# Landing semaphores of the expert-row gathers: one shared ring indexed by issue order in place of one semaphore per buffer slot

A Trainium2 kernel in raw Bass, reviewed for correctness before it was run.

## The reference

~~~python
import math
import jax, jax.numpy as jnp
from jax import lax
import numpy as np
D_MODEL = 1024
BATCH = 1
SEQ = 256
DEPTH = 2
N_META = 16
EPS = 1e-6
MASK_VALUE = -1e30
SWA_HEADS = 8
SWA_KV_HEADS = 2
SWA_HEAD_DIM = 64
SWA_WINDOW = 128
SWA_BLOCK = 128
MLA_HEADS = 8
MLA_Q_LORA = 384
MLA_KV_LORA = 256
MLA_NOPE_DIM = 64
MLA_ROPE_DIM = 32
MLA_V_DIM = 64
MLA_QUERY_BLOCK = 128
ROPE_THETA = 10000.0
ATTN_ALIGN = 128
ATTN_SPLITS = (SWA_HEADS * SWA_HEAD_DIM, SWA_KV_HEADS * SWA_HEAD_DIM, SWA_KV_HEADS * SWA_HEAD_DIM,
               MLA_Q_LORA, MLA_KV_LORA, MLA_ROPE_DIM)
ATTN_IN = sum(ATTN_SPLITS)
ATTN_MIX = SWA_HEADS * SWA_HEAD_DIM + MLA_HEADS * MLA_V_DIM
GLA_HEADS = 4
GLA_KEY_DIM = D_MODEL // 2
GLA_VALUE_DIM = D_MODEL
GLA_HEAD_K = GLA_KEY_DIM // GLA_HEADS
GLA_HEAD_V = GLA_VALUE_DIM // GLA_HEADS
GLA_GATE_RANK = 16
GLA_GATE_TAU = 16.0
GLA_CHUNK = 64
GLA_SPLITS = (GLA_KEY_DIM, GLA_KEY_DIM, GLA_VALUE_DIM, GLA_VALUE_DIM, GLA_GATE_RANK)
GLA_IN = sum(GLA_SPLITS)
PEER_N_KEYS = 128
PEER_EXPERTS = PEER_N_KEYS ** 2
PEER_HEADS = 8
PEER_TOPK = 16
PEER_KEY_DIM = 128
PEER_TOKEN_BLOCK = 256
N_ATTN_LAYERS = (DEPTH + 1) // 2
N_GLA_LAYERS = DEPTH // 2
kernel_name = "hybrid_swa_mla_gla_peer_meta"
def rmsnorm(x, g):
    xf = x.astype(jnp.float32)
    y = xf * lax.rsqrt(jnp.mean(xf * xf, axis=-1, keepdims=True) + EPS)
    return (y * g.astype(jnp.float32)).astype(x.dtype)
def split_cols(t, sizes):
    idx = [int(v) for v in np.cumsum(sizes)[:-1]]
    return jnp.split(t, idx, axis=-1)
def rope_tables(n, offset):
    pos = (jnp.arange(n) - offset).astype(jnp.float32)
    inv = ROPE_THETA ** (-jnp.arange(0, MLA_ROPE_DIM, 2, dtype=jnp.float32) / MLA_ROPE_DIM)
    ang = pos[:, None] * inv[None, :]
    return jnp.cos(ang), jnp.sin(ang)
def apply_rope(x, cos, sin):
    xf = x.astype(jnp.float32)
    x1, x2 = jnp.split(xf, 2, axis=-1)
    return jnp.concatenate([x1 * cos - x2 * sin, x2 * cos + x1 * sin], axis=-1).astype(x.dtype)
def swa_sink_attention(q, k, v, sinks, valid):
    B, Lp, Hq, d = q.shape
    nb = Lp // SWA_BLOCK
    G = Hq // SWA_KV_HEADS
    qb = q.reshape(B, nb, SWA_BLOCK, SWA_KV_HEADS, G, d)
    def with_prev(t):
        tb = t.reshape(t.shape[0], nb, SWA_BLOCK, *t.shape[2:])
        prev = jnp.concatenate([jnp.zeros_like(tb[:, :1]), tb[:, :-1]], axis=1)
        return jnp.concatenate([prev, tb], axis=2)
    kb = with_prev(k)
    vb = with_prev(v)
    validb = with_prev(valid[None])[0]
    q_idx = jnp.arange(SWA_BLOCK) + SWA_BLOCK
    k_idx = jnp.arange(2 * SWA_BLOCK)
    diff = q_idx[:, None] - k_idx[None, :]
    band = (diff >= 0) & (diff < SWA_WINDOW)
    mask = band[None] & validb[:, None, :]
    s = jnp.einsum('bnqhgd,bnkhd->bnhgqk', qb, kb).astype(jnp.float32) * (d ** -0.5)
    s = jnp.where(mask[None, :, None, None], s, MASK_VALUE)
    sink = jnp.broadcast_to(sinks.reshape(SWA_KV_HEADS, G).astype(jnp.float32)[None, None, :, :, None, None],
                            s.shape[:-1] + (1,))
    p = jax.nn.softmax(jnp.concatenate([s, sink], axis=-1), axis=-1)[..., :-1]
    o = jnp.einsum('bnhgqk,bnkhd->bnqhgd', p.astype(v.dtype), vb)
    return o.reshape(B, Lp, Hq * d)
def mla_attention(q_nope, q_rope, k_nope, k_rope, v, valid):
    B, Lp, H, _ = q_nope.shape
    nb = Lp // MLA_QUERY_BLOCK
    scale = (MLA_NOPE_DIM + MLA_ROPE_DIM) ** -0.5
    k_idx = jnp.arange(Lp)
    def block(i):
        start = i * MLA_QUERY_BLOCK
        qn = lax.dynamic_slice_in_dim(q_nope, start, MLA_QUERY_BLOCK, axis=1)
        qr = lax.dynamic_slice_in_dim(q_rope, start, MLA_QUERY_BLOCK, axis=1)
        s = (jnp.einsum('bqhd,bkhd->bhqk', qn, k_nope)
             + jnp.einsum('bqhd,bkd->bhqk', qr, k_rope)).astype(jnp.float32) * scale
        q_idx = start + jnp.arange(MLA_QUERY_BLOCK)
        mask = (k_idx[None, :] <= q_idx[:, None]) & valid[None, :]
        s = jnp.where(mask, s, MASK_VALUE)
        p = jax.nn.softmax(s, axis=-1).astype(v.dtype)
        return jnp.einsum('bhqk,bkhd->bqhd', p, v)
    o = lax.map(block, jnp.arange(nb))
    return jnp.transpose(o, (1, 0, 2, 3, 4)).reshape(B, Lp, H * MLA_V_DIM)
def attn_mixer(h, w_in, q_norm, w_uq, kv_norm, w_ukv, sinks, w_out):
    B, L, D = h.shape
    pad = (-L) % ATTN_ALIGN
    Lp = L + pad
    proj = jnp.pad(h @ w_in, ((0, 0), (pad, 0), (0, 0)))
    qa, ka, va, cq, ckv, kr = split_cols(proj, ATTN_SPLITS)
    valid = jnp.arange(Lp) >= pad
    o_a = swa_sink_attention(qa.reshape(B, Lp, SWA_HEADS, SWA_HEAD_DIM),
                             ka.reshape(B, Lp, SWA_KV_HEADS, SWA_HEAD_DIM),
                             va.reshape(B, Lp, SWA_KV_HEADS, SWA_HEAD_DIM), sinks, valid)
    qh = (rmsnorm(cq, q_norm) @ w_uq).reshape(B, Lp, MLA_HEADS, MLA_NOPE_DIM + MLA_ROPE_DIM)
    q_nope, q_rope = qh[..., :MLA_NOPE_DIM], qh[..., MLA_NOPE_DIM:]
    kvh = (rmsnorm(ckv, kv_norm) @ w_ukv).reshape(B, Lp, MLA_HEADS, MLA_NOPE_DIM + MLA_V_DIM)
    k_nope, v_b = kvh[..., :MLA_NOPE_DIM], kvh[..., MLA_NOPE_DIM:]
    cos, sin = rope_tables(Lp, pad)
    q_rope = apply_rope(q_rope, cos[:, None, :], sin[:, None, :])
    k_rope = apply_rope(kr, cos, sin)
    o_b = mla_attention(q_nope, q_rope, k_nope, k_rope, v_b, valid)
    o = jnp.concatenate([o_a, o_b], axis=-1)[:, pad:]
    return o @ w_out
def gla_mixer(h, w_in, w_gate, b_gate, out_norm, w_out):
    B, L, D = h.shape
    C = GLA_CHUNK
    pad = (-L) % C
    Lp = L + pad
    nc = Lp // C
    proj = jnp.pad(h @ w_in, ((0, 0), (pad, 0), (0, 0)))
    q, k, v, r, g1 = split_cols(proj, GLA_SPLITS)
    valid = (jnp.arange(Lp) >= pad).astype(jnp.float32)[None, :, None]
    log_a = jax.nn.log_sigmoid((g1 @ w_gate + b_gate).astype(jnp.float32)) / GLA_GATE_TAU
    qf = (q.astype(jnp.float32) * GLA_HEAD_K ** -0.5).reshape(B, nc, C, GLA_HEADS, GLA_HEAD_K)
    kf = (k.astype(jnp.float32) * valid).reshape(B, nc, C, GLA_HEADS, GLA_HEAD_K)
    vf = (v.astype(jnp.float32) * valid).reshape(B, nc, C, GLA_HEADS, GLA_HEAD_V)
    bcum = jnp.cumsum(log_a.reshape(B, nc, C, GLA_HEADS, GLA_HEAD_K), axis=2)
    q_dec = qf * jnp.exp(bcum)
    k_dec = kf * jnp.exp(-bcum)
    k_end = kf * jnp.exp(bcum[:, :, -1:] - bcum)
    chunk_decay = jnp.exp(bcum[:, :, -1])
    tri = jnp.tril(jnp.ones((C, C), dtype=bool))
    a = jnp.einsum('bnqhd,bnkhd->bnhqk', q_dec, k_dec)
    a = jnp.where(tri, a, 0.0)
    o_intra = jnp.einsum('bnhqk,bnkhe->bnqhe', a, vf)
    def step(state, inp):
        qd, ke, vc, dec = inp
        o = jnp.einsum('bqhd,bhde->bqhe', qd, state)
        state = dec[..., None] * state + jnp.einsum('bkhd,bkhe->bhde', ke, vc)
        return state, o
    state0 = jnp.zeros((B, GLA_HEADS, GLA_HEAD_K, GLA_HEAD_V), jnp.float32)
    xs = (jnp.moveaxis(q_dec, 1, 0), jnp.moveaxis(k_end, 1, 0),
          jnp.moveaxis(vf, 1, 0), jnp.moveaxis(chunk_decay, 1, 0))
    _, o_inter = lax.scan(step, state0, xs)
    o = (o_intra + jnp.moveaxis(o_inter, 0, 1)).reshape(B, Lp, GLA_HEADS, GLA_HEAD_V)
    o = rmsnorm(o, out_norm)
    rg = jax.nn.silu(r.astype(jnp.float32)).reshape(B, Lp, GLA_HEADS, GLA_HEAD_V)
    o = (o * rg).reshape(B, Lp, GLA_VALUE_DIM)[:, pad:].astype(h.dtype)
    return o @ w_out
def peer_ffn(h, w_query, sub_keys, expert_u, expert_v):
    B, L, D = h.shape
    T = B * L
    tb = PEER_TOKEN_BLOCK
    n_blocks = -(-T // tb)
    flat = jnp.pad(h.reshape(T, D), ((0, n_blocks * tb - T), (0, 0))).reshape(n_blocks, tb, D)
    k = PEER_TOPK
    def block(xb):
        q = (xb @ w_query).reshape(tb, PEER_HEADS, 2, PEER_KEY_DIM // 2)
        s = jnp.einsum('thpd,pnd->thpn', q, sub_keys).astype(jnp.float32)
        top_s, top_i = lax.top_k(s, k)
        cand_s = top_s[:, :, 0, :, None] + top_s[:, :, 1, None, :]
        cand_i = top_i[:, :, 0, :, None] * PEER_N_KEYS + top_i[:, :, 1, None, :]
        best_s, best_j = lax.top_k(cand_s.reshape(tb, PEER_HEADS, k * k), k)
        idx = jnp.take_along_axis(cand_i.reshape(tb, PEER_HEADS, k * k), best_j, axis=-1)
        gate = jax.nn.softmax(best_s, axis=-1)
        u = expert_u[idx]
        act = jax.nn.gelu(jnp.einsum('thkd,td->thk', u, xb).astype(jnp.float32))
        w = (gate * act).astype(xb.dtype)
        return jnp.einsum('thk,thkd->td', w, expert_v[idx])
    out = lax.map(block, flat).reshape(n_blocks * tb, D)[:T]
    return out.reshape(B, L, D)
def setup_inputs(seed: int = 0) -> dict:
    key = jax.random.key(seed)
    ks = jax.random.split(key, 22)
    def nrm(i, shape, scale):
        return jax.random.normal(ks[i], shape, jnp.float32) * scale
    NA, NG = N_ATTN_LAYERS, N_GLA_LAYERS
    return {
        "x": nrm(0, (BATCH, SEQ, D_MODEL), 1.0),
        "meta_tokens": nrm(1, (N_META, D_MODEL), 1.0),
        "attn_norm": 1.0 + nrm(2, (NA, D_MODEL), 0.02),
        "attn_w_in": nrm(3, (NA, D_MODEL, ATTN_IN), D_MODEL ** -0.5),
        "mla_q_norm": 1.0 + nrm(4, (NA, MLA_Q_LORA), 0.02),
        "mla_w_uq": nrm(5, (NA, MLA_Q_LORA, MLA_HEADS * (MLA_NOPE_DIM + MLA_ROPE_DIM)), MLA_Q_LORA ** -0.5),
        "mla_kv_norm": 1.0 + nrm(6, (NA, MLA_KV_LORA), 0.02),
        "mla_w_ukv": nrm(7, (NA, MLA_KV_LORA, MLA_HEADS * (MLA_NOPE_DIM + MLA_V_DIM)), MLA_KV_LORA ** -0.5),
        "swa_sinks": nrm(8, (NA, SWA_HEADS), 0.5),
        "attn_w_out": nrm(9, (NA, ATTN_MIX, D_MODEL), ATTN_MIX ** -0.5),
        "gla_norm": 1.0 + nrm(10, (NG, D_MODEL), 0.02),
        "gla_w_in": nrm(11, (NG, D_MODEL, GLA_IN), D_MODEL ** -0.5),
        "gla_w_gate": nrm(12, (NG, GLA_GATE_RANK, GLA_KEY_DIM), GLA_GATE_RANK ** -0.5),
        "gla_b_gate": nrm(13, (NG, GLA_KEY_DIM), 0.1),
        "gla_out_norm": 1.0 + nrm(14, (NG, GLA_HEAD_V), 0.02),
        "gla_w_out": nrm(15, (NG, GLA_VALUE_DIM, D_MODEL), GLA_VALUE_DIM ** -0.5),
        "ffn_norm": 1.0 + nrm(16, (DEPTH, D_MODEL), 0.02),
        "peer_w_query": nrm(17, (DEPTH, D_MODEL, PEER_HEADS * PEER_KEY_DIM), D_MODEL ** -0.5),
        "peer_sub_keys": nrm(18, (DEPTH, 2, PEER_N_KEYS, PEER_KEY_DIM // 2), (PEER_KEY_DIM // 2) ** -0.5),
        "peer_u": nrm(19, (DEPTH, PEER_EXPERTS, D_MODEL), D_MODEL ** -0.5),
        "peer_v": nrm(20, (DEPTH, PEER_EXPERTS, D_MODEL), (PEER_HEADS * PEER_TOPK) ** -0.5),
        "final_norm": 1.0 + nrm(21, (D_MODEL,), 0.02),
    }
def reference(x, meta_tokens, attn_norm, attn_w_in, mla_q_norm, mla_w_uq, mla_kv_norm, mla_w_ukv,
              swa_sinks, attn_w_out, gla_norm, gla_w_in, gla_w_gate, gla_b_gate, gla_out_norm, gla_w_out,
              ffn_norm, peer_w_query, peer_sub_keys, peer_u, peer_v, final_norm):
    B = x.shape[0]
    meta = jnp.broadcast_to(meta_tokens.astype(x.dtype)[None], (B, N_META, x.shape[-1]))
    h = jnp.concatenate([meta, x], axis=1)
    for layer in range(DEPTH):
        i = layer // 2
        if layer % 2 == 0:
            h = h + attn_mixer(rmsnorm(h, attn_norm[i]), attn_w_in[i], mla_q_norm[i], mla_w_uq[i],
                               mla_kv_norm[i], mla_w_ukv[i], swa_sinks[i], attn_w_out[i])
        else:
            h = h + gla_mixer(rmsnorm(h, gla_norm[i]), gla_w_in[i], gla_w_gate[i], gla_b_gate[i],
                              gla_out_norm[i], gla_w_out[i])
        h = h + peer_ffn(rmsnorm(h, ffn_norm[layer]), peer_w_query[layer], peer_sub_keys[layer],
                         peer_u[layer], peer_v[layer])
    return rmsnorm(h, final_norm)[:, N_META:]
_drawn_inputs = setup_inputs
def setup_inputs(seed=0):
    import zlib
    import numpy as np
    out = dict(_drawn_inputs(seed))
    spreads = {}
    factors = {'attn_norm': 5.688,
     'mla_q_norm': 8.0,
     'mla_kv_norm': 8.0,
     'swa_sinks': 64.0,
     'gla_norm': 2.686,
     'gla_out_norm': 19.144,
     'ffn_norm': 31.117,
     'final_norm': 7.555}
    for name, (base, spread) in spreads.items():
        noise = np.random.default_rng([zlib.crc32(name.encode()), seed]).standard_normal(out[name].shape)
        drawn = base * np.exp(spread * noise) if base else spread * noise
        out[name] = __import__('jax').numpy.asarray(drawn.astype(out[name].dtype))
    for name, factor in factors.items():
        out[name] = (out[name] * factor).astype(out[name].dtype)
    return out
~~~

## The kernel before

This version passed the check below.

Parts that the change does not touch are left out, as marked.

~~~python
import numpy as np
import concourse.bass as bass
from concourse import mybir
from contextlib import ExitStack
F32 = mybir.dt.float32
U32 = mybir.dt.uint32
ALU = mybir.AluOpType
ACT = mybir.ActivationFunctionType
AX = mybir.AxisListType.X
P = 128
D = 1024
KC = D // P
N_META, SEQ = 16, 256
NB = 3
ROWS = NB * P
PAD = ROWS - N_META - SEQ
LIVE = ROWS - PAD
EPS = 1e-6
NEG = -1e30
HEADS = 16
HALF = HEADS // 2
HD = 64
QD = 96
ROPE = 16
Q_LORA, KV_LORA = 384, 256
WINDOW = 128
GH, GK, GV = 4, 128, 256
GKD, GVD, RANK = GH * GK, GH * GV, 16
TAU = 16.0
CHUNK = 64
TOPK, N_KEYS, PH = 16, 128, 8
EXPERTS = N_KEYS * N_KEYS
U_RING, V_RING = 7, 10
WSLOTS = 2
GATHERED = [(0, 0, 0)] + [(layer, b, x) for layer in range(2) for b in (1, 2) for x in range(PH)]
TILES = len(GATHERED)
SHARE = (1, 5, 9)
LEAD = 4
ADD_BEHIND = LEAD + 2
GAIN_PART = 32
HEAD_GROUPS = ((0,), (1, 2, 3), (4, 5, 6, 7))
CONST_PARTS = [("ident", P), ("pick", P), ("place", P), ("iota", TOPK), ("tri", P), ("after", P),
               ("chunks", 2), ("neghalf", 8), ("cos", NB * ROPE), ("sin", NB * ROPE), ("mask_swa", 432), ("mask_mla", 432)]
CONST_AT = {}
_at = 0
for _n, _w in CONST_PARTS:
    CONST_AT[_n] = (_at, _w)
    _at += _w
CONST_COLS = _at
LIVE_CONSTS = CONST_AT["cos"][0]
SCORE_AT = {2: (0, 272), 0: (272, 16), 1: (288, 144)}
SCORES = 432
LIVE_AT = (0, N_META, N_META + P)
def constants():
    c = np.zeros((P, CONST_COLS), np.float32)
    def put(name, a):
        at, w = CONST_AT[name]
        c[:, at:at + w] = a.reshape(P, w)
    i = np.arange(P)
    put("ident", np.eye(P, dtype=np.float32))
    put("pick", (PAD + i[None] // PH == i[:, None]).astype(np.float32))
    put("place", (PAD + i[:, None] // PH == i[None]).astype(np.float32))
    put("iota", np.broadcast_to(np.arange(TOPK, dtype=np.float32), (P, TOPK)))
    same = i[:, None] // CHUNK == i[None] // CHUNK
    put("tri", (same & (i[:, None] <= i[None])).astype(np.float32))
    put("after", (same & (i[:, None] > i[None])).astype(np.float32))
    put("chunks", (i[:, None] // CHUNK == np.arange(2)[None]).astype(np.float32))
    put("neghalf", np.full((P, 8), -0.5, np.float32))
    inv = np.float32(10000.0) ** (-np.arange(0, 2 * ROPE, 2, dtype=np.float32) / np.float32(2 * ROPE))
    pos = np.stack([i + at for at in LIVE_AT], axis=1).astype(np.float32)
    ang = (pos[:, :, None] * inv[None, None]).astype(np.float32)
    put("cos", np.cos(ang))
    put("sin", np.sin(ang))
    for name, window in (("mask_swa", WINDOW), ("mask_mla", ROWS)):
        m = np.zeros((P, SCORES), np.float32)
        for b, (at, w) in SCORE_AT.items():
            q, k = (LIVE_AT[b] + i)[:, None], np.arange(w)[None]
            m[:, at:at + w] = np.where(((k <= q) & (q - k < window)) | ((b == 0) & (i[:, None] >= N_META)), 0.0, NEG)
        put(name, m)
    return c
class Steps:
    def __init__(self, eng, sem):
        self.eng, self.sem, self.n = eng, sem, 0
    def did(self, ins):
        ins.then_inc(self.sem, 1)
        self.n += 1
    def settle(self):
        self.eng.wait_ge(self.sem, self.n)
    def chain(self, ins):
        self.did(ins)
        self.settle()
def gain_units(n):
    return [("gain", n, i) for i in range(2)]
def query_group(x):
    return next(n for n, heads in enumerate(HEAD_GROUPS) if x in heads)
def early_gla_units(b):
    return [("tr_gla", b, i) for i in range(2)] + [("g1T", b), ("la", b), ("after", b)]
def gla_units(full, rest):
    return (
        [("tr_gla", full, i) for i in range(2)] + [("g1T", full), ("gk", full)] + [("gk", b) for b in rest]
        + [("la", full), ("gq", full), ("gv", full, 0), ("after", full), ("cum", full), ("decay", full), ("tr_qd", full), ("tr_kd", full)]
        + [("gv", b, 0) for b in rest] + [("att", full), ("gv", full, 1)] + [("gv", b, 1) for b in rest] + [("gr", full, 0)]
        + [("st", b, i) for b in rest for i in range(2)] + [("u0", full, i) for i in range(2)]
        + [("o", full, i) for i in range(2)] + [("gr", full, 1)] + [("u1", full, i) for i in range(2)]
        + gain_units(3 if full == 1 else 5) + [("tr_go", full, i) for i in range(2)] + [("go", full, i) for i in range(2)]
        + [("tr_ffn1", full, i) for i in range(2)] + [("pq1", full, n) for n in range(len(HEAD_GROUPS))]
        + gain_units(4 if full == 1 else 6))
def gla_weights(full, rest):
    last = rest[-1] if rest else full
    return [(("gk", full), ("gk", last)), (("gq", full), ("gq", full)), (("gv0", full), ("gv", last, 0)),
            (("gv1", full), ("gv", last, 1)), (("gr0", full), ("gr", full, 0)), (("gr1", full), ("gr", full, 1)),
            (("gla_out0", full), ("go", full, 0)), (("gla_out1", full), ("go", full, 1)),
            (("wq1_0", full), ("pq1", full, 1)), (("wq1_1", full), ("pq1", full, 2))]
META_UNITS = [("tr_meta", 0), ("tr_meta", 1), ("pq_rows", 0), ("pq_rows", 1), ("pq_T",)]
def query_units(b):
    return [("tr_ffn0", b, i) for i in range(2)] + (gain_units(2) if b == 2 else []) + [("pq0", b, n) for n in range(len(HEAD_GROUPS))]
UNITS = (
    gain_units(0) + [("tr_attn", b, i) for b in range(NB) for i in range(2)] + [(n, b) for n in ("mid", "low", "qa") for b in range(NB)]
    + [(n, b, i) for n in ("tr_low", "uq", "ukv") for b in range(NB) for i in range(2)] + [("sk", 0), ("sk", 1)]
    + [("tr_o", 0, 0), ("tr_o", 0, 1), ("ao", 0, 0), ("ao", 0, 1)] + gain_units(1) + [("tr_o", b, i) for b in (1, 2) for i in range(2)]
    + META_UNITS + [("ao", 1, 0), ("ao", 1, 1)] + query_units(1)
    + [("ao", 2, 0), ("ao", 2, 1)] + query_units(2)
    + early_gla_units(0) + gla_units(1, [0]) + gla_units(2, []))
UNIT_AT = {u: n for n, u in enumerate(UNITS)}
assert len(UNIT_AT) == len(UNITS)
WEIGHTS = [("in_mid", ("mid", 2)), ("in_low", ("low", 2)), ("in_qa", ("qa", 2)), ("uq", ("uq", 2, 1)), ("ukv", ("ukv", 2, 1)),
           ("attn_out0", ("ao", 2, 0)), ("attn_out1", ("ao", 2, 1))]
WEIGHTS += gla_weights(1, [0]) + gla_weights(2, [])
GROUP_AT = {g: n for n, (g, _) in enumerate(WEIGHTS)}
UNIT_BANKS = (5, 6, 7)
def build(nc, io):
    ctx = ExitStack()
    with ctx:
        def sb(name, shape, dt=F32):
            return ctx.enter_context(nc.sbuf_tensor(name, shape, dt))
        def sem(name):
            return ctx.enter_context(nc.semaphore(name))
# ... lines 138 to 144 left out
        wring = sb("wring", [P, WSLOTS, KC * 512])
        arena = sb("arena", [P, (U_RING + V_RING) * D + TOPK * P])
        gws = sb("gws", [P, 10128])
        small = sb("small", [P, 64])
# ... lines 149 to 152 left out
        def part(t, at, *shape):
            n = int(np.prod(shape))
            ap = t[:, at:at + n]
            if len(shape) == 1:
                return ap
            names = "abcd"[:len(shape)]
            return ap.rearrange(f"p ({' '.join(names)}) -> p {' '.join(names)}", **dict(zip(names, shape)))
        def const(name):
            at, w = CONST_AT[name]
            return con[:, at:at + w]
        ident = const("ident")
        bank = ctx.enter_context(nc.psum_tensor("bank", [P, 8 * 512], F32))
# ... lines 165 to 167 left out
        def take(*shape):
            nonlocal at
            ap = part(arena, at, *shape)
            at += int(np.prod(shape))
            return ap
        v_all = take(NB, HEADS, HD)
        low = take(NB, Q_LORA + KV_LORA + 2 * ROPE)
# ... lines 175 to 184 left out
        rt = take(4 * NB * HALF * ROPE)
        assert at <= (U_RING + V_RING) * D + TOPK * P, at
        wq0 = part(gws, 0, 2, KC, 512)
        q_rows = part(gws, 2 * KC * 512, D)
# ... lines 189 to 194 left out
        def acst(name):
            a, w = CONST_AT[name]
            return acon[:, a - LIVE_CONSTS:a - LIVE_CONSTS + w]
        urow = part(arena, 0, U_RING, D)
        vrow = part(arena, U_RING * D, V_RING, D)
        wdiag = part(arena, (U_RING + V_RING) * D, TOPK, P)
        top = sb("top", [P, 2, TOPK])
        top_i = sb("top_i", [P, 2, TOPK], U32)
# ... lines 203 to 212 left out
        picked = sb("picked", [P, 2, TOPK])
        idx = sb("idx", [P, 4, TOPK], U32)
        dots = sb("dots", [P, 2, TOPK])
        gl = sb("gl", [P, TOPK])
# ... lines 217 to 223 left out
        def gtake(*shape):
            nonlocal gat
            ap = part(gws, gat, *shape)
            gat += int(np.prod(shape))
            return ap
        gq = gtake(GKD)
        gk = gtake(2, GKD)
# ... lines 231 to 250 left out
        wq0_in = sem("wq0_in")
        w_in = [sem(f"w_in{i}") for i in range(WSLOTS)]
        filled = [sem(f"filled{i}") for i in UNIT_BANKS]
        emptied = [sem(f"emptied{i}") for i in UNIT_BANKS]
        d_step = sem("d_step")
        norm_ms = sem("norm_ms")
        norm_rs = sem("norm_rs")
        hn_ready = sem("hn_ready")
        low_ready = sem("low_ready")
        heads_ready = sem("heads_ready")
        staged = sem("staged")
        transposed = sem("transposed")
        qT_ready = sem("qT_ready")
        kT_ready = sem("kT_ready")
        scored = sem("scored")
        masked = sem("masked")
        nm_ready = sem("nm_ready")
        probs_ready = sem("probs_ready")
        p_transposed = sem("p_transposed")
        pt_low = sem("pt_low")
        pt_high = sem("pt_high")
        pv_done = sem("pv_done")
        o_taken = sem("o_taken")
        minus_abs = sem("minus_abs")
        gate_exp1 = sem("gate_exp1")
        state1_ready = sem("state1_ready")
        gate_log = sem("gate_log")
        decay_ready = sem("decay_ready")
        kd_ready = sem("kd_ready")
        kend_ready = sem("kend_ready")
        silu_tanh = sem("silu_tanh")
        og_ready = sem("og_ready")
        den_ready = sem("den_ready")
        u_in = [sem(f"u_in{i}") for i in range(U_RING)]
        v_in = [sem(f"v_in{i}") for i in range(V_RING)]
        u_used = sem("u_used")
        v_mixed = sem("v_mixed")
        v_added = sem("v_added")
        idx_ready = sem("idx_ready")
        go = {e: sem(f"go_{e}") for e in ("pool", "act", "dve", "pe")}
        rows_zero = sem("rows_zero")
        sk_zero = sem("sk_zero")
        x_ready = sem("x_ready")
        scores_ready = sem("scores_ready")
        scores_taken = sem("scores_taken")
        best_ready = sem("best_ready")
        gate_exp = sem("gate_exp")
        dots_ready = sem("dots_ready")
        gelu_ready = sem("gelu_ready")
        wgt_ready = sem("wgt_ready")
        diag_ready = sem("diag_ready")
        y_added = sem("y_added")
        out_done = sem("out_done")
        def at_least(eng, semaphore, n):
            if not (isinstance(n, int) and n <= 0):
                eng.wait_ge(semaphore, n)
        def pipeline(eng, head_step):
            head_step(0, 0, 0, (0, 1, 2))
            for latent in range(2):
                with eng.Fori(3 * latent, 3 * latent + 3) as j:
                    head_step(2 * j + 1, 1, latent)
                    head_step(2 * j + 2, 0, latent)
            head_step(HEADS - 3, 1, 1)
            head_step(HEADS - 2, 0, 1, (-1, 0, 1))
            head_step(HEADS - 1, 1, 1, (-1, 0))
            head_step(HEADS, 0, 1, (-1,))
        KEY_BLOCKS = [(2, 1), (2, 2), (1, 1)]
        def live_parts(b):
            return P if b else N_META
        def unit_bank(u):
            return UNIT_BANKS[UNIT_AT[u] % 3]
        def wait_filled(eng, u):
            n = UNIT_AT[u]
            eng.wait_ge(filled[n % 3], n // 3 + 1)
        def wait_emptied(eng, u):
            n = UNIT_AT[u]
            eng.wait_ge(emptied[n % 3], n // 3 + 1)
        def is_emptied(ins, u):
            ins.then_inc(emptied[UNIT_AT[u] % 3], 1)
        PASSES = {1: [0, 1], 2: [2]}
        def place_of(b, full):
            return int(b != full)
        def nth_gate(b):
            return b + 1
        FIRST = {1: 10, 2: 18}
        OUT_NORM = {1: 8, 2: 11}
        EARLY = 4
        TENSOR_AT = ((7, 11, 12, 15), (1, 2, 5, 9), (2, 3, 8, 9, 12), (0, 4, 6, 10, 12), (2, 6, 10), (0, 3, 12), (0, 5, 9, 12))
        VECTOR_AT = ((5, 10), (8, 12), (4, 14), (12,), (3, 6, 10), (10, 12), ())
        SCALAR_AT = ((3,), (0, 2, 3), (0, 2), (0, 1, 2), (0, 1, 2), (0,), (0, 1), (0,))
        EARLY_TENSOR_AT = ((7, 11), (1, 9))
        EARLY_VECTOR_AT = ((5, 10), (8, 12))
        EARLY_SCALAR_AT = ((3,), (0, 2), (0,))
        def mixer_turn(i):
            for b, first in FIRST.items():
                if 0 <= i - first < len(SCALAR_AT):
                    return b, i - first
            return None, 0
        def by_vector(g):
            return SHARE if mixer_turn(g + 1)[0] and mixer_turn(g + 1)[1] < len(TENSOR_AT) else ()
        def by_tensor(g):
            return [k for k in range(TOPK) if k not in by_vector(g)]
        MIXED, ADDED = [0], [0]
        for g in range(TILES):
            MIXED.append(MIXED[-1] + len(by_tensor(g)))
            ADDED.append(ADDED[-1] + len(by_vector(g)))
        def wait_second_used(eng, g, k):
            if k in by_vector(g):
                eng.wait_ge(v_added, ADDED[g] + by_vector(g).index(k) + 1)
            else:
                eng.wait_ge(v_mixed, MIXED[g] + by_tensor(g).index(k) + 1)
        def u_slot(g, k):
            return (TOPK * g + k) % U_RING
        def v_slot(g, k):
            return (TOPK * g + k) % V_RING
        def wait_landed(eng, kind, g, k):
            landed, ring = ((u_in, U_RING), (v_in, V_RING))[kind]
            n = TOPK * g + k
            eng.wait_ge(landed[n % ring], 16 * (n // ring + 1))
        block = ctx.enter_context(nc.Block())
        GAIN_ROW = (0, 4, 2, 6, 2, 6, 8)
        NORMS = [(0, b) for b in range(3)] + [(1, b) for b in range(3)] + [(2, 0), (2, 1), (3, 1), (4, 2), (5, 2), (6, 1), (6, 2)]
        def wait_normed(eng, n, b):
            eng.wait_ge(hn_ready, NORMS.index((n, b)) + 1)
        @block.sync
        def _(sp):
            sp.dma_start(h[PAD:P, 0, :], io["meta_tokens"]).then_inc(x_in, 16)
            sp.dma_start(h[:, 1:3, :], io["x"].rearrange("a (b p) d -> p (a b) d", p=P)).then_inc(x_in, 16)
            sp.dma_start(ident, io["consts"][:, 0:P]).then_inc(rows_in, 16)
            for r, source in ((0, io["attn_norm"]), (2, io["gla_norm"]), (4, io["ffn_norm"]), (8, io["final_norm"])):
                sp.dma_start(gain_rows[r:r + 2 * source.shape[0], :], source.rearrange("l (i c) -> (l i) c", i=2)).then_inc(rows_in, 16)
            sp.dma_start(con[:, P:], io["consts"][:, P:LIVE_CONSTS]).then_inc(con_in, 16)
            sources = {
                "in_qa": (io["attn_w_in"][0, :, 0:512], KC), "in_mid": (io["attn_w_in"][0, :, 512:1024], KC),
                "in_low": (io["attn_w_in"][0, :, 1024:1440], KC),
                "uq": (io["mla_w_uq"][0], Q_LORA // P), "ukv": (io["mla_w_ukv"][0], KV_LORA // P),
            }
            for i in range(2):
                c = slice(512 * i, 512 * i + 512)
                sources[f"attn_out{i}"] = (io["attn_w_out"][0, :, c], KC)
                for full in PASSES:
                    sources[f"gla_out{i}", full] = (io["gla_w_out"][0, :, c], KC)
                    sources[f"wq1_{i}", full] = (io["peer_w_query"][1, :, c], KC)
                    sources[f"gv{i}", full] = (io["gla_w_in"][0, :, 1024 + 512 * i:1536 + 512 * i], KC)
                    sources[f"gr{i}", full] = (io["gla_w_in"][0, :, 2048 + 512 * i:2560 + 512 * i], KC)
                    sources[("gq", "gk")[i], full] = (io["gla_w_in"][0, :, c], KC)
            def load_group(n):
                if n >= WSLOTS:
                    wait_filled(sp, WEIGHTS[n - WSLOTS][1])
                src, kc = sources[WEIGHTS[n][0]]
                w = src.shape[1]
                sp.dma_start(part(wring[:, n % WSLOTS, :], 0, kc, w),
                             src.rearrange("(k p) n -> p k n", p=P)).then_inc(w_in[n % WSLOTS], 16)
            load_group(0)
            sp.dma_start(acon, io["consts"][:, LIVE_CONSTS:CONST_COLS]).then_inc(small_in, 16)
            sp.dma_start(low_gain[:, 0:Q_LORA], io["mla_q_norm"].broadcast_to([P, Q_LORA])).then_inc(small_in, 16)
            sp.dma_start(low_gain[:, Q_LORA:], io["mla_kv_norm"].broadcast_to([P, KV_LORA])).then_inc(small_in, 16)
            sp.dma_start(sink[:, 0:HALF], io["swa_sinks"].broadcast_to([P, HALF])).then_inc(small_in, 16)
            for layer in range(2):
                sp.dma_start(cand[:, P * layer:P * layer + P].rearrange("n (s d) -> n s d", s=2),
                             io["peer_sub_keys"][layer].rearrange("s n d -> n s d")).then_inc(small_in, 16)
            load_group(1)
            sp.dma_start(g1w[:, :, :], io["gla_w_in"][0, :, 3072:3088].rearrange("(k p) n -> p k n", p=P)).then_inc(small_in, 16)
            sp.dma_start(wgate[0:RANK, :], io["gla_w_gate"][0]).then_inc(small_in, 16)
            sp.dma_start(wgate[RANK:RANK + 1, :], io["gla_b_gate"]).then_inc(small_in, 16)
            sp.dma_start(onorm[:, :], io["gla_out_norm"].broadcast_to([P, GV])).then_inc(small_in, 16)
            for n in range(2, len(WEIGHTS)):
                name = WEIGHTS[n][0]
                load_group(n)
                if name == "attn_out1":
                    sp.wait_ge(staged, 2 * HEADS)
                    for i in range(2):
                        sp.dma_start(wq0[:, i], io["peer_w_query"][0, :, 512 * i:512 * i + 512].rearrange("(k p) n -> p k n", p=P))\
                            .then_inc(wq0_in, 16)
            for i in range(2):
                wait_normed(sp, 6, i + 1)
                sp.dma_start(io["out"][0, P * i:P * i + P, :], hn[:, i + 1, :]).then_inc(out_done, 16)
            sp.wait_ge(out_done, 32)
        @block.gpsimd
        def _(pool):
            n_root = [0]
            def root(ap_in, ap_out, w):
                n_root[0] += 1
                pool.wait_ge(norm_ms, n_root[0])
                nc.gpsimd.tensor_tensor(ap_out, ap_in, const("neghalf")[:, 0:w], ALU.pow).then_inc(norm_rs, 1)
            for t in (low[:, 0], q_all[:, 0], k_all[:, 0], q_all[:, 1:3, 0:HALF, HD:QD], k_all[:, 1:3, 0:HALF, HD:QD]):
                nc.gpsimd.memset(t, 0.0).then_inc(rows_zero, 1)
            pool.wait_ge(con_in, 16)
            root(small[:, 0:3], small[:, 3:6], 3)
            root(small[:, 6:12], small[:, 12:18], 6)
            def stage(hh, par):
                pool.wait_ge(transposed, hh + 1)
                pool.sem_inc(go["pool"], 1)
                nc.gpsimd.tensor_copy(q_stage[:, par], q_all[:, :, hh, :]).then_inc(staged, 1)
                nc.gpsimd.tensor_copy(k_stage[:, par], k_all[:, :, hh, :]).then_inc(staged, 1)
            for kind in range(2):
                pool.wait_ge(heads_ready, kind + 1)
                with pool.Fori(kind * HALF // 2, kind * HALF // 2 + HALF // 2) as j:
                    for par in range(2):
                        stage(2 * j + par, par)
            root(small[:, 0:1], small[:, 3:4], 1)
            def gather(kind, g, k):
                layer = GATHERED[g][0]
                n = TOPK * g + k
                if kind == 0:
                    at_least(pool, u_used, n - U_RING + 1)
                elif n >= V_RING:
                    wait_second_used(pool, (n - V_RING) // TOPK, (n - V_RING) % TOPK)
                table, ring, landed = ((io["peer_u"], urow, u_in), (io["peer_v"], vrow, v_in))[kind]
                slot = n % (U_RING, V_RING)[kind]
                nc.gpsimd.indirect_dma_start(
                    out=ring[:, slot, :], out_offset=None, in_=table.rearrange("l e d -> (l e) d"),
                    in_offset=bass.IndirectOffsetOnAxis(ap=idx[:, g % 4, k:k + 1], axis=0)).then_inc(landed[slot], 16)
            def chosen(g):
                pool.wait_ge(idx_ready, g + 1)
            def small_root(b):
                root(small[:, b:b + 1], small[:, 3 + b:4 + b], 1)
            chosen(0)
            for k in range(U_RING):
                gather(0, 0, k)
            small_root(1)
            for k in range(U_RING, TOPK):
                gather(0, 0, k)
            for k in range(8):
                gather(1, 0, k)
            chosen(1)
            for k in range(TOPK):
                gather(0, 1, k)
                if k < 8:
                    gather(1, 0, k + 8)
            for i in range(2, TILES + 1):
                full, turn = mixer_turn(i)
                if i < TILES:
                    chosen(i)
                for k in range(TOPK):
                    if i < TILES:
                        gather(0, i, k)
                    if k >= LEAD:
                        gather(1, i - 1, k - LEAD)
                    elif i > 2:
                        gather(1, i - 2, TOPK - LEAD + k)
                    if k == 13 and i in (2, EARLY, 26):
                        small_root({2: 2, EARLY: 0, 26: 1}[i])
                    if k == 13 and full and turn == 0 or k == 15 and full and turn == 5:
                        small_root(full)
                    if k == 11 and full and turn == 4:
                        root(gms[:, 0:4], gms[:, 4:8], 4)
            for k in range(TOPK - LEAD, TOPK):
                gather(1, TILES - 1, k)
            small_root(2)
        @block.tensor
        def _(pe):
# ... lines 503 to 511 left out
            def transposes(u, sources, width=P, parts=P):
                b = begin(u)
                for i, src in enumerate(sources):
                    last = nc.tensor.transpose(bank[0:width, b * 512 + i * parts:b * 512 + (i + 1) * parts], src, ident[0:parts, 0:parts])
                end(last, u)
# ... lines 517 to 538 left out
            def spread_gains(n):
                for i in range(2):
                    u = begin(("gain", n, i))
                    row = GAIN_PART + GAIN_ROW[n] + i
                    pick_row = ident[GAIN_PART:GAIN_PART + 10, row:row + 1].broadcast_to([10, P])
                    end(nc.tensor.matmul(bk(u), pick_row, gain_rows[0:10, :], start=True, stop=True), ("gain", n, i))
            pe.wait_ge(rows_in, 80)
# ... lines 546 to 557 left out
            for b in range(NB):
                for half, cs in enumerate((range(0, 4), range(4, 5))):
                    n = live_parts(b)
                    transposes(("tr_low", b, half), [low[0:n, b, c * P:c * P + P] for c in cs], parts=n)
# ... lines 562 to 568 left out
            def transpose_qk(hh, par):
# ... lines 570 to 572 left out
                pe.sem_inc(go["pe"], 1)
                for i, st in enumerate((q_stage, k_stage)):
                    for b in range(NB):
                        n, a = live_parts(b), i * 512 + LIVE_AT[b]
# ... lines 577 to 588 left out
            def transpose_probs(hh, par):
# ... lines 590 to 592 left out
                pe.sem_inc(go["pe"], 1)
                for at, (b, kb) in enumerate(KEY_BLOCKS):
                    a = SCORE_AT[b][0] + LIVE_AT[kb]
                    last = nc.tensor.transpose(bk(4, at * P, at * P + P), prob[:, par, a:a + P], ident)
# ... lines 597 to 600 left out
            def head_values(hh):
# ... lines 602 to 605 left out
                for b in range(NB):
                    for kb in range(b + 1):
                        n = live_parts(kb)
                        at = KEY_BLOCKS.index((b, kb)) if kb else b
                        last = nc.tensor.matmul(bk(6, b * HD, b * HD + HD), probT[0:n, int(kb == 0), at * P:at * P + P],
                                                v_all[0:n, kb, hh, :], start=(kb == 0), stop=(kb == b))
# ... lines 612 to 663 left out
            def queries(layer, b, n):
# ... lines 665 to 667 left out
                u = begin((f"pq{layer}", b, n))
                for at, x in enumerate(HEAD_GROUPS[n]):
                    w = part(weights((f"wq1_{x // 4}", b)), 0, KC, 512) if layer else wq0[:, x // 4]
                    for k in range(KC):
                        last = nc.tensor.matmul(bk(u, at * P, at * P + P), w[:, k, (x % 4) * P:(x % 4) * P + P],
                                                hT[:, k, b * P:b * P + P], start=(k == 0), stop=(k == KC - 1))
                end(last, (f"pq{layer}", b, n))
            def scores(g):
# ... lines 676 to 678 left out
                at_least(pe, scores_taken, g)
                nc.tensor.matmul(score, qT[:, b - 1, x, :] if g else q_meta[:, :], skT[:, layer, :], start=True, stop=True)\
                    .then_inc(scores_ready, 1)
            def mix(g, picks):
                layer, b, x = GATHERED[g]
                mine = by_tensor(g)
                for k in picks:
# ... lines 686 to 692 left out
                    for i in range(2):
                        last = nc.tensor.matmul(yacc[:, 512 * i:512 * i + 512], wdiag[:, k, :],
                                                vrow[:, v_slot(g, k), 512 * i:512 * i + 512], start=first, stop=last_one)
                    last.then_inc(v_mixed, 1)
            def gate_rows(b):
# ... lines 698 to 720 left out
            def mixer(full):
# ... lines 722 to 724 left out
                def states(u, i, place, c):
# ... lines 726 to 730 left out
                    end(last, u)
                tr_stream("tr_gla", 2 if full == 1 else 4, full)
                yield
                gate_rows(full)
# ... lines 735 to 787 left out
                for i in range(2):
                    u = ("o", full, i)
                    ub = begin(u)
                    for x in (2 * i, 2 * i + 1):
                        a = ub * 512 + (x % 2) * GV
                        nc.tensor.matmul(bank[:, a:a + GV], atm[:, x * GK:x * GK + GK], gv[:, 0, x * GV:x * GV + GV],
                                         start=True, stop=False)
                        for c, st in enumerate((state0, state1)):
                            last = nc.tensor.matmul(bank[c * CHUNK:c * CHUNK + CHUNK, a:a + GV],
                                                    qdT[:, x * GK + c * CHUNK:x * GK + c * CHUNK + CHUNK],
# ... lines 798 to 804 left out
                yield
                spread_gains(3 if full == 1 else 5)
                yield
                pe.wait_ge(og_ready, full)
# ... lines 809 to 816 left out
                yield
                tr_stream("tr_ffn1", 3 if full == 1 else 5, full)
                yield
                for n in range(len(HEAD_GROUPS)):
                    queries(1, full, n)
                    yield
                spread_gains(4 if full == 1 else 6)
                yield
            for half in range(2):
# ... lines 826 to 837 left out
            tr_stream("tr_ffn0", 1, 1)
            for n in range(len(HEAD_GROUPS)):
                queries(0, 1, n)
                if n == 0:
                    scores(1)
            scores(2)
            chunks = iter(())
            for i in range(1, TILES + 1):
                full, turn = mixer_turn(i)
                if full and turn == 0:
                    chunks = mixer(full)
                if i == EARLY:
                    chunks = early_gates(0, 1)
                at = TENSOR_AT[turn] if full and turn < len(TENSOR_AT) else ()
                if 0 <= i - EARLY < len(EARLY_TENSOR_AT):
                    at = EARLY_TENSOR_AT[i - EARLY]
                late = full and turn in (5, 6)
                for k in range(TOPK):
# ... lines 856 to 863 left out
                    if k in at:
                        next(chunks)
                    if k == 3 and i + 2 < TILES and not late:
                        scores(i + 2)
                    if k == 4 and full and turn == 6:
# ... lines 869 to 872 left out
        def _(act):
            def copy_unit(u, dst, src=None, width=512, parts=P):
                b = unit_bank(u)
                wait_filled(act, u)
                is_emptied(nc.scalar.activation(dst, bank[0:parts, b * 512:b * 512 + width] if src is None else src(b),
                                                ACT.Copy), u)
            def take_T(name, b, chunks=((0, 4), (4, 8)), tokens=P):
                for half, (c0, c1) in enumerate(chunks):
                    n = c1 - c0
                    copy_unit((name, b, half), hT[:, c0:c1, b * P + P - tokens:b * P + P],
# ... lines 883 to 908 left out
            def exps(hh, par):
# ... lines 910 to 912 left out
                for b in range(NB):
                    a, w = SCORE_AT[b]
                    nc.scalar.activation(prob[:, par, a:a + w], prob[:, par, a:a + w], ACT.Exp, bias=nm[:, b:b + 1],
                                         accum_out=stat[:, par, 6 + b:7 + b])
                nc.scalar.activation(stat[:, par, 9:12], nm, ACT.Exp, bias=sink[:, bass.ds(hh, 1)]).then_inc(probs_ready, 1)
            def head_step(i, par, latent, live=range(-1, 3)):
                if 2 in live:
# ... lines 920 to 942 left out
            def take_queries(layer, b, n):
                first, width = HEAD_GROUPS[n][0], len(HEAD_GROUPS[n]) * P
                copy_unit((f"pq{layer}", b, n), qT[:, b - 1, first:first + len(HEAD_GROUPS[n]), :].rearrange("p h n -> p (h n)"), width=width)
            def gate_exps(g):
                act.wait_ge(best_ready, g + 1)
# ... lines 948 to 952 left out
            def diagonals(g, half):
                act.wait_ge(wgt_ready, g + 1)
                for k in by_tensor(g):
# ... lines 956 to 958 left out
                    if before:
                        wait_second_used(act, before[0], k)
                    nc.scalar.activation(wdiag[:, k, :], ident if g else const("place"), ACT.Copy,
                                         scale=wgt[:, g % 2, k:k + 1]).then_inc(diag_ready, 1)
            def take_g(u, dst, scale=1.0):
# ... lines 964 to 986 left out
            def mixer(full):
# ... lines 988 to 1032 left out
                nc.scalar.activation(sq, gr, ACT.Tanh).then_inc(silu_tanh, 1)
                take_gains(3 if full == 1 else 5)
                yield
                take_T("tr_go", full)
# ... lines 1037 to 1042 left out
                take_queries(1, full, 2)
                take_gains(4 if full == 1 else 6)
                yield
            meta_queries()
            gate_exps(0)
            take_T("tr_ffn0", 1)
            for n in range(len(HEAD_GROUPS)):
                take_queries(0, 1, n)
            gelus(0)
            take_rows(1)
            gate_exps(1)
            pieces = iter(())
            for i in range(1, TILES + 1):
                full, turn = mixer_turn(i)
                if full and turn == 0:
                    pieces = mixer(full)
                if i == EARLY:
                    pieces = early_gates(0, 1)
                at = SCALAR_AT[turn] if full else ()
                if 0 <= i - EARLY < len(EARLY_SCALAR_AT):
                    at = EARLY_SCALAR_AT[i - EARLY]
# ... lines 1064 to 1089 left out
        def _(dve):
# ... lines 1091 to 1096 left out
            def squares(src, junk, out):
                steps.did(v.tensor_tensor_reduce(out=junk, in0=src, in1=src, scale=1.0, scalar=0.0, op0=ALU.mult,
                                                 op1=ALU.add, accum_out=out))
            def mean(ap, width):
                steps.did(v.tensor_scalar(ap, ap, 1.0 / width, EPS, ALU.mult, ALU.add))
            def roots():
# ... lines 1103 to 1293 left out
            def choose_experts(g):
# ... lines 1295 to 1308 left out
                if g >= 4:
                    for k in (by_tensor(g - 4)[-1], *by_vector(g - 4)[-1:]):
                        wait_second_used(dve, g - 4, k)
                v.tensor_tensor(idx[:, g % 4, :], picked[:, 0, :], picked[:, 1, :], ALU.add).then_inc(idx_ready, 1)
            def dot(g, k):
                if k == 0 and (g == 0 or GATHERED[g][2] == 0):
# ... lines 1315 to 1495 left out
SMALL_LOADS = 10
_INS = ["x", "meta_tokens", "attn_norm", "attn_w_in", "mla_q_norm", "mla_w_uq", "mla_kv_norm", "mla_w_ukv", "swa_sinks",
        "attn_w_out", "gla_norm", "gla_w_in", "gla_w_gate", "gla_b_gate", "gla_out_norm", "gla_w_out", "ffn_norm",
        "peer_w_query", "peer_sub_keys", "peer_u", "peer_v", "final_norm"]
def kernel(**inputs):
# ... lines 1501 to 1506 left out
    io = {n: nc.dram_tensor(n, a.shape, mybir.dt.from_np(a.dtype), kind="ExternalInput").ap() for n, a in arrays.items()}
    io["out"] = nc.dram_tensor("out", (1, SEQ, D), F32, kind="ExternalOutput").ap()
# ... lines 1509 to 1512 left out
~~~

## The change

The change replaces the 17 per-slot landing semaphores (`u_in`, `v_in`) with a ring of 12 shared ones. A new generator, `gathers()`, lists the indirect row loads in the order in which the Pool engine issues them. A first-table row and a second-table row issued in the same step form one group and share one semaphore. `LANDING` gives each row its semaphore and the cumulative count that shows its group has landed, and `wait_landed` waits for that count.

~~~diff
--- before.py
+++ after.py
@@ -37,8 +37,9 @@
 SHARE = (1, 5, 9)
 LEAD = 4
 ADD_BEHIND = LEAD + 2
 GAIN_PART = 32
+LAND_RING = 12
 HEAD_GROUPS = ((0,), (1, 2, 3), (4, 5, 6, 7))
 CONST_PARTS = [("ident", P), ("pick", P), ("place", P), ("iota", TOPK), ("tri", P), ("after", P),
                ("chunks", 2), ("neghalf", 8), ("cos", NB * ROPE), ("sin", NB * ROPE), ("mask_swa", 432), ("mask_mla", 432)]
 CONST_AT = {}
@@ -88,8 +89,17 @@
         self.eng.wait_ge(self.sem, self.n)
     def chain(self, ins):
         self.did(ins)
         self.settle()
+def gathers():
+    yield from ([(0, 0, k)] for k in range(TOPK))
+    yield from ([(1, 0, k)] for k in range(TOPK // 2))
+    yield from ([(0, 1, k)] + ([(1, 0, k + TOPK // 2)] if k < TOPK // 2 else []) for k in range(TOPK))
+    for i in range(2, TILES + 1):
+        for k in range(TOPK):
+            second = [(1, i - 1, k - LEAD)] if k >= LEAD else [(1, i - 2, TOPK - LEAD + k)] if i > 2 else []
+            yield ([(0, i, k)] if i < TILES else []) + second
+    yield from ([(1, TILES - 1, k)] for k in range(TOPK - LEAD, TOPK))
 def gain_units(n):
     return [("gain", n, i) for i in range(2)]
 def query_group(x):
     return next(n for n, heads in enumerate(HEAD_GROUPS) if x in heads)
@@ -280,10 +290,9 @@
         kend_ready = sem("kend_ready")
         silu_tanh = sem("silu_tanh")
         og_ready = sem("og_ready")
         den_ready = sem("den_ready")
-        u_in = [sem(f"u_in{i}") for i in range(U_RING)]
-        v_in = [sem(f"v_in{i}") for i in range(V_RING)]
+        landed = [sem(f"landed{i}") for i in range(LAND_RING)]
         u_used = sem("u_used")
         v_mixed = sem("v_mixed")
         v_added = sem("v_added")
         idx_ready = sem("idx_ready")
@@ -362,12 +371,16 @@
         def u_slot(g, k):
             return (TOPK * g + k) % U_RING
         def v_slot(g, k):
             return (TOPK * g + k) % V_RING
+        LANDING, counts = {}, [0] * LAND_RING
+        for n, rows in enumerate(gathers()):
+            counts[n % LAND_RING] += 16 * len(rows)
+            for row in rows:
+                LANDING[row] = (n % LAND_RING, counts[n % LAND_RING])
         def wait_landed(eng, kind, g, k):
-            landed, ring = ((u_in, U_RING), (v_in, V_RING))[kind]
-            n = TOPK * g + k
-            eng.wait_ge(landed[n % ring], 16 * (n // ring + 1))
+            n, count = LANDING[kind, g, k]
+            eng.wait_ge(landed[n], count)
         block = ctx.enter_context(nc.Block())
         GAIN_ROW = (0, 4, 2, 6, 2, 6, 8)
         NORMS = [(0, b) for b in range(3)] + [(1, b) for b in range(3)] + [(2, 0), (2, 1), (3, 1), (4, 2), (5, 2), (6, 1), (6, 2)]
         def wait_normed(eng, n, b):
@@ -455,13 +468,13 @@
                 if kind == 0:
                     at_least(pool, u_used, n - U_RING + 1)
                 elif n >= V_RING:
                     wait_second_used(pool, (n - V_RING) // TOPK, (n - V_RING) % TOPK)
-                table, ring, landed = ((io["peer_u"], urow, u_in), (io["peer_v"], vrow, v_in))[kind]
+                table, ring = ((io["peer_u"], urow), (io["peer_v"], vrow))[kind]
                 slot = n % (U_RING, V_RING)[kind]
                 nc.gpsimd.indirect_dma_start(
                     out=ring[:, slot, :], out_offset=None, in_=table.rearrange("l e d -> (l e) d"),
-                    in_offset=bass.IndirectOffsetOnAxis(ap=idx[:, g % 4, k:k + 1], axis=0)).then_inc(landed[slot], 16)
+                    in_offset=bass.IndirectOffsetOnAxis(ap=idx[:, g % 4, k:k + 1], axis=0)).then_inc(landed[LANDING[kind, g, k][0]], 16)
             def chosen(g):
                 pool.wait_ge(idx_ready, g + 1)
             def small_root(b):
                 root(small[:, b:b + 1], small[:, 3 + b:4 + b], 1)
~~~

## The check

The check is the build for the chip, then a run in the instruction-level simulator with its race detector on. The run must end, and the outputs must be finite and agree with the reference within bounds. The ways it can end:

A. it passes
B. a data race: two accesses to the same memory (SBUF, PSUM or DRAM) that nothing orders, a PSUM bank conflict among them
C. a semaphore race: a wait that different increments can meet, or an increment or clear that is not ordered with a wait and can change what the wait sees
D. deadlock or hang: instructions wait on each other for ever, whether the build finds the cycle, the simulator stops, or the run times out
E. NaN or inf turns up in an output or on the way
F. wrong values: finite, but they differ from the reference by more than the check allows
G. a read of memory that was never written or still holds another tile's data, or an access out of bounds
H. the build refuses the kernel: no space, an operand or instruction that the hardware rules do not allow, or a check of the builder such as low-precision accumulation
I. the chip stops the program with an error

## The review, before the run

**Mirror of the issue order.** `gathers()` yields 16 first-table rows, then 8 second-table rows. Sixteen mixed steps follow, then 16 steps for each `i` in 2..33, then 4 tail rows. This matches the Pool code row for row, including the missing second row at `i == 2, k < 4`. Every row has a `LANDING` entry. The highest count is about 1500. Safe.

**Inside a group.** Both rows add 16 to the same semaphore, and both waiters ask for the sum of the two. Neither row alone can meet the wait. Safe.

**Data slots.** `u_used`, `v_mixed` and `v_added` still guard `urow` and `vrow`. Slot numbers, tables and offsets are unchanged.

**Reuse of a semaphore after 12 groups.** Group n must be known to have landed before group n+12 is issued. The old code got this free, because a semaphore belonged to a slot and the slot's reuse wait covered it. The Trainium skill's DMA page says that two DMAs in flight on one semaphore let the later one's completions fill the earlier one's count, and that one queue does not order completions.

- Steady state (`i` = 2..32): group G issues u row G-8 after `u_used >= G-14`. Group G-12 held u row G-20, which is used by then. The dot that used it waited for the whole group. Safe.
- Tail (groups 536..555): the last u wait gives `u_used >= 521`, and each v gather waits for the v row ten back. Group 540 reuses group 528, with u row 520 and v row (31,4). Both are covered, and so are the later tail groups. Safe.
- Prelude, groups 16..23 (`gather(1, 0, k)`, k = 0..7): these carry no u row. They also carry no v wait, since n < `V_RING`. The last wait before them is for u row 15, `at_least(pool, u_used, n - U_RING + 1)` = 9, so only dots 0..8 are known done. Groups 16..20 reuse the semaphores of u4..u8 and are covered. Group 21 (v5) goes to `landed[9]`, last used by u9, and nothing proves that u9 has landed. DVE's wait for dot 9 is `landed[9] >= 16`, and v5's 16 can meet it in place of u9's. Groups 22 and 23 do the same to u10 and u11.
- Tile 1, groups 34 and 35 (u rows 26 and 27): these reuse the semaphores of groups 22 and 23 (v6, v7). The last v wait in that loop is for v15 and proves only that v5 was mixed. From k = 8 no v row is gathered. No v wait before them shows that the waits for v6 on `landed[10] >= 32` and v7 on `landed[11] >= 32` have passed.
- Groups 24..27 reuse the semaphores of u12..u15. They are covered if `chosen(1)` follows the dots of tile 0. The DVE order is not shown.

The prelude would need a ring of at least 15 (23 - 8). Twelve exceeds both data rings, but a group index advances without any u progress during the eight v-only groups.

**New dependency.** A dot now also waits for the v row of its group. Dot (1,2) needs v(0,10), which needs v(0,0) mixed and so the weights of tile 0. This hangs if DVE forms those weights only after dot (1,2). The old code already needed them before dot (1,3), so the margin shrinks by one step. A hang is possible but unlikely.

**Values.** In practice u9 is issued many gathers before v5, so the data would probably be right. The fault is the missing order, which the race detector judges.

Least trusted: `LAND_RING = 12` against the run `for k in range(8): gather(1, 0, k)`.

Chances: A 13%, B 6%, C 70%, D 8%, E 0.5%, F 1%, G 0.5%, H 0.5%, I 0.5%.

Forecast: C

## The result

The version failed with a semaphore race.

~~~text
SemaphoreRace: Pool (I-313) increments semaphore 151:landed9 from 16 to 32 and is not ordered after DVE (I-10196)'s wait for it >= 16, which can be met by Pool (I-271) (incremented it to 16) and also by this update: on hardware the wait may pass after either.
~~~

## The repair

A later version passed the same check. Against the failing version:

~~~diff
--- before.py
+++ after.py
@@ -32,19 +32,19 @@
 EXPERTS = N_KEYS * N_KEYS
 U_RING, V_RING = 7, 10
 WSLOTS = 2
 GATHERED = [(0, 0, 0)] + [(layer, b, x) for layer in range(2) for b in (1, 2) for x in range(PH)]
 TILES = len(GATHERED)
 SHARE = (1, 5, 9)
 LEAD = 4
 ADD_BEHIND = LEAD + 2
 GAIN_PART = 32
-LAND_RING = 12
+LAND_RING = 24
 HEAD_GROUPS = ((0,), (1, 2, 3), (4, 5, 6, 7))
 CONST_PARTS = [("ident", P), ("pick", P), ("place", P), ("iota", TOPK), ("tri", P), ("after", P),
                ("chunks", 2), ("neghalf", 8), ("cos", NB * ROPE), ("sin", NB * ROPE), ("mask_swa", 432), ("mask_mla", 432)]
 CONST_AT = {}
 _at = 0
 for _n, _w in CONST_PARTS:
     CONST_AT[_n] = (_at, _w)
     _at += _w
 CONST_COLS = _at
~~~

## Why

**The lines.** `LAND_RING = 12` is too small for the order that `gathers()` lists. `wait_landed` waits for a cumulative count on a semaphore that another group uses again 12 groups later. No printed wait is there to hold Pool until a semaphore's old waiter has passed before it adds to that semaphore. The order has to come from other waits, above all those that guard the data slots.

**The count.** Groups 0..15 are first-table rows 0..15 of tile 0. Groups 16..23 are second-table rows 0..7 of tile 0, issued by `for k in range(8): gather(1, 0, k)`. Semaphore 9 is used by group 9 (first-table row 9) and then by group 21 (second-table row 5). Each group holds one row, so the count goes 0 to 16 to 32. Only `LANDING[0, 0, 9]` is `(9, 16)`, so the DVE wait in the message is the wait for row 9. The update to 32 is row 5 of the second table.

**The missing order.** The last `u_used` wait before group 21 belongs to row 15: `at_least(pool, u_used, n - U_RING + 1)` gives 9, so rows 0..8 are known used. The rows of groups 16..23 have n below `V_RING`, so `elif n >= V_RING` waits for nothing. Pool can therefore issue group 21 before DVE has passed its wait for row 9. That is the reported race. In the old code `v_in` and `u_in` were separate, and each semaphore's next use was also its slot's next use, so the slot wait covered both.

Groups 22 and 23 stand the same way against rows 10 and 11. The tool message names only the one on semaphore 9, so these and the later places are reasoned, not run.

**The repair.** `LAND_RING = 24` is the only changed line. It is a cure, because, as far as the printed code shows, the existing waits now come before every reuse:

- Groups 0..23 each have a semaphore of their own. Row 9's semaphore is next used by group 33, which gathers first-table row 25 after `u_used >= 19`.
- Groups 40..47 reuse the semaphores of second-table rows 0..7. Rows 10..15 had to wait for rows 0..5. Second-table row 16 (group 44) waits for row 6, and row 17 (group 45) waits for row 7. Groups 46 and 47 come after both.
- From group 48 to group 535, group G carries first-table row G-8 and second-table row G-28. Group G-24 held first-table row G-32 and also, for groups 48..55, second-table row G-40 or, from group 68, second-table row G-52. The slot waits for these rows have already passed.
- In the tail, groups 553..555 reuse groups 529..531, which carry first-table rows 521..523. The final `u_used >= 521` does not reach those rows. These three groups first wait for rows of tile 32 to be mixed, which needs that tile's weights, and these should need all its dots.

The repaired version passed. It uses 24 landing semaphores where the original had 17. By the same reasoning, with the same inferred step in the tail, a ring of 23 would also do (not run). At 22, group 45 would add to the semaphore of second-table row 7 before row 17's wait for it.

**Not settled.** The DVE order is left out, so it is not shown whether `chosen(1)` or `chosen(2)` would have covered some of the other places at ring 12. The dot and weight code is also left out, so the step from mixed rows to finished dots is inferred.

## On a chip

Harm is possible: the Trainium skill's DMA page says that when two DMAs in flight share a semaphore, the later one's early engine completions can fill the earlier one's count, so DVE could use first-table row 9 before all of it has landed. Eleven other gathers are issued between the two rows, so it may be rare; no chip run is shown.

## The review in hindsight

The forecast was right. The deciding step was to number the groups and ask, for the eight second-table rows of the prelude, what the last wait had proved: "so only dots 0..8 are known done", which put group 21 against row 9 on `landed[9]`.

One statement was weaker than written, and another was right but not worked out. "The prelude would need a ring of at least 15 (23 - 8)" is a lower bound for that stretch only. For the review's own next case, second-table rows 6 and 7, the second-table slot waits show that the old waits have passed only from a ring of 23 on, so 15 was not shown to be a repair.

The tail line "Both are covered, and so are the later tail groups" was not worked out. At ring 12, group 541 reuses group 529, which holds first-table row 521, while `u_used >= 521` proves only rows 0..520. The second-table waits do cover it: group 529 also holds row 5 of tile 31, which Pool knows mixed before group 541, and the mix of that row waited for the whole group, first-table row 521 included.

## What to carry to other kernels

When per-slot completion semaphores are replaced by a shared ring, the slot's reuse wait need not protect the semaphore any more. For every group n and ring size R, name the wait that proves that group n-R has landed, or that all its waiters have passed, before group n is issued. Do this separately for the prelude and the tail, where one stream advances without the other and first-use rows carry no wait. A ring larger than each data ring proves nothing if two streams share it.
